# A change to a kernel

A Trainium2 kernel in raw Bass. Each change is traced through the code before it is run; then its result is given, and at the end why.

## The inputs

From the reference program:

~~~python
D_MODEL = 1024
BATCH = 1
SEQ = 512
DEPTH = 2
DEC_BATCH = 8
DEC_SEQ = 16
PAST_LEN = 256
CHUNK = 64
N_A = DEPTH // 2
N_B = DEPTH - N_A
HEAD_A = 64
H_A = D_MODEL // HEAD_A
LORA_DECAY = 64
LORA_AAA = 64
LORA_GATE = 128
HEAD_B = 64
H_B = D_MODEL // HEAD_B
D_B = H_B * HEAD_B
D_FF = -(-8 * D_MODEL // (3 * 256)) * 256
QBLK = 128
RMS_EPS = 1e-5
GN_EPS = 64e-5
SCALE = HEAD_B ** -0.5
F32 = jnp.float32
kernel_name = 'rwkv7_fox_yoco_stream_step'
_drawn_inputs = setup_inputs
def setup_inputs(seed: int = 0) -> dict:
    key = jax.random.key(seed)
    ks = iter(jax.random.split(key, 48))
    nrm = lambda shape, scale: scale * jax.random.normal(next(ks), shape, jnp.float32)
    uni = lambda shape, lo, hi: jax.random.uniform(next(ks), shape, jnp.float32, lo, hi)
    D = D_MODEL
    return {
        'x_prompt': nrm((BATCH, SEQ, D), 1.0),
        'x_sample': nrm((DEC_BATCH, DEC_SEQ, D), 1.0),
        'state_shift': nrm((N_A, DEC_BATCH, D), 1.0),
        'state_wkv': nrm((N_A, DEC_BATCH, H_A, HEAD_A, HEAD_A), 0.5),
        'cache_k': nrm((DEC_BATCH, PAST_LEN, H_B, HEAD_B), 1.0),
        'cache_v': nrm((DEC_BATCH, PAST_LEN, H_B, HEAD_B), 1.0),
        'cache_logf': jax.nn.log_sigmoid(uni((DEC_BATCH, PAST_LEN, H_B), 1.0, 4.0)),
        'ln1_g': 1.0 + nrm((DEPTH, D), 0.02),
        'ln2_g': 1.0 + nrm((DEPTH, D), 0.02),
        'w_gate': nrm((DEPTH, D, D_FF), D ** -0.5),
        'w_up': nrm((DEPTH, D, D_FF), D ** -0.5),
        'w_down': nrm((DEPTH, D_FF, D), D_FF ** -0.5),
        'mu': uni((N_A, 6, D), 0.0, 1.0),
        'w_r': nrm((N_A, D, D), D ** -0.5),
        'w_k': nrm((N_A, D, D), D ** -0.5),
        'w_v': nrm((N_A, D, D), D ** -0.5),
        'w_o': nrm((N_A, D, D), D ** -0.5),
        'w0': uni((N_A, D), -5.0, 1.0),
        'w1': nrm((N_A, D, LORA_DECAY), D ** -0.5),
        'w2': nrm((N_A, LORA_DECAY, D), 0.1 * LORA_DECAY ** -0.5),
        'a0': nrm((N_A, D), 0.5),
        'a1': nrm((N_A, D, LORA_AAA), D ** -0.5),
        'a2': nrm((N_A, LORA_AAA, D), 0.1 * LORA_AAA ** -0.5),
        'g1': nrm((N_A, D, LORA_GATE), D ** -0.5),
        'g2': nrm((N_A, LORA_GATE, D), LORA_GATE ** -0.5),
        'k_k': 0.85 + nrm((N_A, D), 0.02),
        'k_a': 1.0 + nrm((N_A, D), 0.02),
        'r_k': nrm((N_A, H_A, HEAD_A), 0.1),
        'lnx_g': 1.0 + nrm((N_A, D), 0.02),
        'lnx_b': nrm((N_A, D), 0.02),
        'kv_g': 1.0 + nrm((D,), 0.02),
        'w_kvf': nrm((D, 2 * D_B + H_B), D ** -0.5),
        'b_f': uni((H_B,), 1.0, 4.0),
        'w_q': nrm((N_B, D, D_B), D ** -0.5),
        'w_ob': nrm((N_B, D_B, D), D_B ** -0.5),
        'final_g': 1.0 + nrm((D,), 0.02),
    }
def setup_inputs(seed=0):
    import zlib
    import numpy as np
    out = dict(_drawn_inputs(seed))
    spreads = {}
    factors = {'ln2_g': 2.987,
     'w1': 8.0,
     'w2': 8.0,
     'k_k': 8.794,
     'k_a': 2.703,
     'lnx_g': 4.817,
     'lnx_b': 4.442,
     'kv_g': 2.771,
     'final_g': 8.655,
     'cache_k': 3.299,
     'cache_v': 2.954,
     'cache_logf': 8.0}
    for name, (base, spread) in spreads.items():
        noise = np.random.default_rng([zlib.crc32(name.encode()), seed]).standard_normal(out[name].shape)
        drawn = base * np.exp(spread * noise) if base else spread * noise
        out[name] = __import__('jax').numpy.asarray(drawn.astype(out[name].dtype))
    for name, factor in factors.items():
        out[name] = (out[name] * factor).astype(out[name].dtype)
    return out
~~~

## The kernel

This version passes the check below. Parts that the changes do not touch are left out, as marked.

~~~python
import numpy as np
D = 1024
P = 128
NF = D // P
TP = 512
NS = 8
TS = 16
T = TP + NS * TS
HALF = T // 2
NT = T // P
NPT = TP // P
HD = 64
NH = D // HD
PAST = 256
# ... lines 15 to 31 stand in the diff
def tables():
    t = np.zeros((P, TABLE_W), np.float32)
    def put(name, a):
        lo, hi = TABLE[name]
        t[:, lo:hi] = a
    row, col = np.arange(P)[:, None], np.arange(P)[None, :]
# ... lines 38 to 52 stand in the diff
    keep[TP::TS] = 0
    put("keep", keep[None, :])
# ... lines 55 to 70 left out
def chunk_stream():
# ... lines 72 to 75 left out
    def ffn(layer):
        out, at = [], 0
        for part, tiles in enumerate(FFT):
# ... lines 79 to 84 left out
    s += [("w_kv", n, full) for n in range(2 * D // CW)] + [("w_f", 0, NF * P)]
# ... lines 86 to 92 stand in the diff
    GAMMA = float(np.exp(-0.5))
    start = 16512
    class Space:
        def __init__(self, at, end):
            self.at, self.end = at, end
        def __call__(self, name, shape, dt=F32, rows=P):
            size = 4 * int(np.prod(shape))
            assert self.at + size <= self.end, (name, self.at + size - self.end)
            t = nc.alloc_sbuf_tensor_at(name, [rows, *shape], dt, offset=self.at)
# ... lines 102 to 108 stand in the diff
    rk_heads = fixed("rk_heads", [NF, 2])
    b_f = fixed("b_f", [1])
# ... lines 111 to 117 left out
    r_t = fixed("r_t", [NF, T])
# ... lines 119 to 141 left out
    first = Space(work_at, rings_at)
# ... lines 143 to 148 left out
    early = Space(rkv_at, rkv_end)
# ... lines 150 to 152 left out
    rec = Space(rkv_end, 229344)
    gram = rec("gram", [2, 2, NT, 4, P])
    sig_w = rec("sig_w", [T])
    gate_a = rec("gate_a", [T])
    c_sum = rec("c_sum", [T])
    c_mid = rec("c_mid", [T])
    tmp_q = rec("tmp_q", [T])
    e_neg = rec("e_neg", [T])
    kk = rec("kk", [T])
    bk = rec("bk", [2, T])
# ... lines 163 to 169 left out
    state_p = rec("state_p", [2, HD])
    state_s = rec("state_s", [NS, HD])
    state_d = rec("state_d", [2, HD])
    u_pre = rec("u_pre", [2, HD])
# ... lines 174 to 180 stand in the diff
        return Space(rings_at + part, 229344)
# ... lines 182 to 191 stand in the diff
    past_k = past("past_k", [2, NF, PAST])
# ... lines 193 to 216 left out
    prob_t = ring5("prob_t", [2, TP])
    o_sample = ring5("o_sample", [NF, NS * TS])
# ... lines 219 to 224 stand in the diff
        return vec[:, n, k:k + 1]
    ident = tab("ident")
    def pair_of(bank, rows=P, n=HALF):
# ... lines 228 to 231 left out
    def S(name):
        if name not in semaphores:
            semaphores[name] = nc.alloc_semaphore(name)
        return semaphores[name]
# ... lines 236 to 238 left out
    def take(key, bank, width=1):
        waits = sorted({owner[b] for b in range(bank, bank + width) if owner[b] is not None})
        place[key] = (bank, uses[bank], waits)
        uses[bank] += 1
        for b in range(bank, bank + width):
            owner[b] = (bank, uses[bank])
    def claim(pe, key):
        for bank, n in place[key][2]:
            pe.wait_ge(bank_read[bank], n)
        return place[key][0]
    def fill(mm, key):
        mm.then_inc(bank_filled[place[key][0]], 1)
    def filled(eng, key):
        bank, n, _ = place[key]
        eng.wait_ge(bank_filled[bank], n + 1)
        return bank
    def read(ins, key):
        ins.then_inc(bank_read[place[key][0]], 1)
    def emptied(eng, key):
        bank, n, _ = place[key]
        eng.wait_ge(bank_read[bank], n + 1)
    def emptied_at(*key):
        bank, n, _ = place[key]
        return bank_read[bank], n + 1
    def filled_at(*key):
        bank, n, _ = place[key]
# ... lines 265 to 267 left out
    for n, (w, i, _) in enumerate(stream):
        first_of.setdefault(w, n)
    C_R, C_L, C_K, C_V, C_O = (first_of[w] for w in ("w_r", "w_lora", "w_k", "w_v", "w_o"))
    C_KV, C_F, C_Q, C_OB = (first_of[w] for w in ("w_kv", "w_f", "w_q", "w_ob"))
    C_GU = [[first_of[f"w_gate{l}"], first_of[f"w_gate{l}"] + FFT[0] + 2 * D // CW] for l in (0, 1)]
    C_DN = [[first_of[f"w_down{l}{p}"] for p in (0, 1)] for l in (0, 1)]
    def lin_plan(c, n=4):
        for q in range(n):
# ... lines 276 to 286 stand in the diff
        take(("rms", 1 + 2 * l), 6, 2)
        for part, tiles in enumerate(FFT):
# ... lines 289 to 300 left out
    for c in range(C_V, C_O):
        lin_plan(c, 3)
        if c == C_V:
            take(("zw", 0), 0, 2)
            take(("za", 0), 2, 2)
# ... lines 306 to 312 stand in the diff
            STEPS[3 * (n + 1) + j].append((step, n))
    for k, step, hh in ((4, "s_from", 0), (6, "s_pre", 0), (7, "s_u", 0), (9, "s_out", 0),
                        (10, "s_state", 0), (13, "s_state", 1)):
        STEPS[k].append((step, hh))
    def tile_of(f):
        return 0 <= f < NF
    for i in ROUNDS:
        if i == NF + 1:
            for q in range(4):
                take(("lin", C_O, q), q)
# ... lines 323 to 342 stand in the diff
            if tile_of(i - 2) and k == 1:
# ... lines 344 to 365 left out
    ITEMS = [("s", s, half) for s in range(NS) for half in range(2)] + [("p", hd, n) for hd in range(NH) for n in range(NPT)]
# ... lines 367 to 383 left out
    USERS = ["r", "w", "a", "g", "k", "v", "o", "ffn0", "kv", "q", "ob", "ffn1"]
# ... lines 385 to 403 left out
    chunk_end = {C_L: filled_at("low", 2)}
    for c in list(range(C_R, C_L)) + list(range(C_K, C_V)) + list(range(C_O, C_O + 4)) + list(range(C_KV, C_KV + 4)) \
            + list(range(C_Q, C_Q + 4)) + list(range(C_OB, C_OB + 4)):
        chunk_end[c] = filled_at("lin", c, 3)
    for c in list(range(C_V, C_O)) + list(range(C_KV + 4, C_KV + 8)):
        chunk_end[c] = filled_at("lin", c, 2)
    chunk_end[C_F] = filled_at("f")
    for l in (0, 1):
        for part, tiles in enumerate(FFT):
# ... lines 413 to 453 left out
        hi, lo = chunk_views(c)
# ... lines 455 to 464 left out
        hi, lo = chunk_views(c)
# ... lines 466 to 482 left out
        hi, lo = chunk_views(c)
# ... lines 484 to 508 left out
    def pe_pair(pe, key, c, width, user, m0=0):
        pe.wait_ge(S("w_lo_made"), c + 1)
        hi, lo = chunk_views(c, NF, width)
        xh, xl = x_of(user)
        bank = claim(pe, key)
# ... lines 514 to 524 left out
        before = [u for u in USERS[:use[user]] if x_of(u)[0] is x_of(user)[0]]
# ... lines 526 to 554 left out
        bank = claim(pe, ("rms", j))
# ... lines 556 to 564 left out
        bank = filled(dve, ("rms", j))
# ... lines 566 to 587 left out
        for part, tiles in enumerate(FFT):
# ... lines 589 to 612 left out
        for part, tiles in enumerate(FFT):
# ... lines 614 to 641 left out
        for part, tiles in enumerate(FFT):
# ... lines 643 to 676 left out
        bank = filled(dve, key)
# ... lines 678 to 733 left out
        key = ("low", m)
        bank = filled(act, key)
# ... lines 736 to 783 left out
        for hh in range(2):
# ... lines 785 to 841 left out
    def first_half(ap, m, second=False):
        v = ap.rearrange("p (b c) -> p b c", c=2 * m) if len(ap.shape) == 2 else ap.rearrange("p u (b c) -> p u b c", c=2 * m)
        lo, hi = (m, 2 * m) if second else (0, m)
        return v[:, :, lo:hi] if len(ap.shape) == 2 else v[:, :, :, lo:hi]
    def flat_pair(bank, n=T):
        return ps[:, bank:bank + 2, :].rearrange("p b n -> p (b n)")[:, 0:n]
    def rec_free(eng):
        eng.wait_ge(*chunk_end[C_O - 1])
        for q in range(3):
            emptied(eng, ("lin", C_O - 1, q))
        eng.wait_ge(S("shift_stored"), 16)
# ... lines 853 to 870 stand in the diff
                pe_merge(pe, i, k)
# ... lines 872 to 881 left out
        for key, p0 in ((("zw", f), 0), (("za", f), 64)):
# ... lines 883 to 887 left out
    def pe_norms(pe, f):
        pe.wait_ge(S("kk_squared"), f + 1)
        bank = claim(pe, ("ss", f))
# ... lines 891 to 906 stand in the diff
        for t in range(NT):
            mm = pe.matmul(ps[:, bank, 2 * t:2 * t + 2], k_t[:, f, t * P:(t + 1) * P], rk_heads[:, f, :], start=True, stop=True)
        fill(mm, ("bonus", f))
        for j in range(3):
            bank = claim(pe, ("bk_tok", f, j))
            for n in range(2 * j, min(2 * j + 2, NT)):
                for q in range(2):
                    at = (n % 2 * 2 + q) * P
# ... lines 915 to 952 stand in the diff
            pe.wait_ge(S("state_s_in"), 16 * (f + 1))
        for step, n in STEPS[k]:
            ts = slice(n * P, (n + 1) * P)
            if step == "pre":
# ... lines 957 to 963 stand in the diff
            elif step == "u":
# ... lines 965 to 969 left out
            elif step == "out":
                emptied(pe, ("u", f, n))
                bank = claim(pe, ("state", f, n))
                pe.matmul(ps[:, bank, 0:P], bk_tok[:, b, n, 0, :], u_tok[:, :, :], start=True, stop=False)
# ... lines 974 to 980 stand in the diff
                    mm = pe.matmul(out, score(f, hh, n, "br"), u_tok[:, hh, :], start=False, stop=hh == 1)
# ... lines 982 to 989 left out
            elif step == "s_pre":
                emptied(pe, ("s_from", f))
# ... lines 992 to 998 stand in the diff
# ... lines 999 to 1004 left out
            elif step == "s_out":
                emptied(pe, ("s_u", f))
# ... lines 1007 to 1013 stand in the diff
# ... lines 1014 to 1042 left out
    def act_rec(act, i, chain):
        if tile_of(i + 1):
            act_sigmoids(act, i + 1)
        f = i - 2
# ... lines 1047 to 1052 stand in the diff
            bank = filled(act, ("bonus", f))
# ... lines 1054 to 1056 left out
            for j in range(3):
                bank = filled(act, ("bk_tok", f, j))
                nt = min(2, NT - 2 * j)
# ... lines 1060 to 1067 stand in the diff
                act_prepare(act, i + 1, k, chain)
# ... lines 1069 to 1077 left out
        for key, dst_t, n in ((("zw", f), sig_w, 0), (("za", f), gate_a, 1)):
            bank = filled(act, key)
            read(act.activation(halves(dst_t[:, :]), pair_of(bank), ACT.Exp, scale=-1.0, bias=neg_w0a0[:, n, f:f + 1]), key)
    def act_roots(act, f, done, chain):
# ... lines 1082 to 1088 left out
        if done is not None and tile_of(done):
# ... lines 1090 to 1104 stand in the diff
                bank = filled(act, ("u", f, n))
# ... lines 1106 to 1125 left out
    def act_prepare(act, f, k, chain):
# ... lines 1127 to 1131 left out
        elif k == 8:
# ... lines 1133 to 1146 stand in the diff
            pool.memset(state_p[:, :, :], 0.0).then_inc(S("state_zeroed"), 1)
# ... lines 1148 to 1151 left out
        if tile_of(f):
            pool.wait_ge(S("k_decayed"), f + 1)
            pool.tensor_tensor(k_t[:, f, :], r_t[:, f, :], k_t[:, f, :], MUL).then_inc(S("rk_made"), 1)
# ... lines 1155 to 1166 stand in the diff
                    pool.wait_ge(S("spread_used"), f + 1)
# ... lines 1168 to 1170 left out
                pool.tensor_tensor(spread[:, 1, :, :], v_of(f, SAMPLE, hh).unsqueeze(1).broadcast_to([P, NS, HD]),
                                   tab("stream").unsqueeze(2).broadcast_to([P, NS, HD]), MUL).then_inc(S("v_spread_made"), 1)
# ... lines 1173 to 1185 left out
    def pool_prepare(pool, f, k, chain):
        if k == 3:
            pool.wait_ge(S("kk_root"), f + 1)
            pool.tensor_tensor(kk[:, :], kk[:, :], tmp_q[:, :], MUL).then_inc(S("kk_normed"), 1)
        elif k == 12:
            pool.wait_ge(S("kk_normed"), f + 1)
            pool.wait_ge(S("gate_a_made"), f + 1)
            pool.tensor_tensor(tmp_q[:, :], kk[:, :], gate_a[:, :], MUL).then_inc(S("kk_a_made"), 1)
# ... lines 1194 to 1200 left out
            pool.tensor_tensor(bk[:, 1, :], k_t[:, f, :], e_neg[:, :], MUL).then_inc(S("k_decayed"), 1)
        elif k == 14:
# ... lines 1203 to 1230 stand in the diff
# ... lines 1231 to 1253 left out
    def dve_normed(dve, f):
        groups = k_t[:, f, :].rearrange("p (g i) -> p g i", i=HD)
        dve.wait_ge(S("std_made"), f + 1)
        dve.tensor_tensor(groups, groups, stats[:, 1, :].unsqueeze(2).broadcast_to([P, 2 * NT, HD]), MUL).then_inc(S("y_normed"), 1)
    def dve_keys(dve, f):
        if f:
            dve.wait_ge(S("a_made"), f)
        dve.tensor_scalar(kk[:, :], k_t[:, f, :], col("k_k", f), None, MUL).then_inc(S("kk_made"), 1)
    def dve_norms(dve, f):
        if f:
            dve.wait_ge(S("b_made"), f)
        bank = filled(dve, ("ss", f))
        read(dve.tensor_scalar(halves(tmp_q[:, :]), pair_of(bank), 1e-24, None, MAX), ("ss", f))
    def dve_one_plus(dve, f, chain):
        emptied(dve, ("zw", f))
# ... lines 1269 to 1288 stand in the diff
            x = sig_w[:, (k - 1) * part:k * part]
            ins = dve.reciprocal(x, x)
            if k == 4:
                chain.mark(ins)
        elif k == 5:
            chain.wait()
            if f:
                dve.wait_ge(S("r_made"), f)
            chain(dve.tensor_tensor_scan(c_sum[:, :], tab("keep"), sig_w[:, :], 0.0, MUL, ADD))
# ... lines 1298 to 1308 left out
        elif 7 <= k <= 10:
            x = gate_a[:, (k - 7) * part:(k - 6) * part]
            ins = dve.reciprocal(x, x)
            if k == 10:
                ins.then_inc(S("gate_a_made"), 1)
        elif k == 14:
# ... lines 1315 to 1318 left out
            dve.tensor_tensor(bk[:, 0, :], tmp_q[:, :], e_neg[:, :], MUL).then_inc(S("b_made"), 1)
        elif k == 15:
            dve.wait_ge(S("kk_normed"), f + 1)
# ... lines 1322 to 1350 stand in the diff
                bank = filled(dve, ("pre", f, n))
# ... lines 1352 to 1359 left out
            elif step == "out":
# ... lines 1361 to 1363 left out
                for hh in range(2):
                    rows = slice(hh * HD, (hh + 1) * HD)
                    ins = dve.scalar_tensor_tensor(state_p[rows, hh, :], ps[rows, bank, rows], decays[rows, f % 3, n:n + 1],
# ... lines 1367 to 1436 left out
        bank = claim(pe, ("score", i))
# ... lines 1438 to 1457 left out
        key = out_key(i)
        opens = i < NSI or (i - NSI) % (2 * NPT) == 0
        bank = claim(pe, key) if opens else place[key][0]
# ... lines 1461 to 1547 left out
        bank = filled(dve, ("f",))
# ... lines 1549 to 1624 left out
        dve.tensor_scalar(q_head[:, a % 2, :], query_t[:, a // 2, 0:TP], tab("head")[:, a % 2:a % 2 + 1], HD ** -0.5, MUL, MUL)
        dve.tensor_scalar(c_key_h[:, a % 2, :], c_key[:, 0:TP], tab("head_row", 2 * NH)[:, a:a + 1], None, MUL) \
           .then_inc(S("q_head_made"), 1)
    def pool_fox(pool, chain):
# ... lines 1629 to 1632 left out
        for s in range(NS):
            if s:
                filled(pool, ("score", 2 * s - 1))
            for pp in range(2):
                for half in range(2):
                    at = half * 4 * P + pp * TS
                    v = q_stream[pp * HD:(pp + 1) * HD, at:at + 4 * (P + 2 * TS)].rearrange("p (a b) -> p a b", a=4)[:, :, 0:TS]
                    ins = pool.tensor_scalar(v, query_t[pp * HD:(pp + 1) * HD, 4 * half:4 * half + 4, TP + s * TS:TP + (s + 1) * TS],
                                             HD ** -0.5, 1.0, MUL, MUL)
            ins.then_inc(S("q_stream_made"), 1)
    def store_state_p(sp, f):
        for hh in range(2):
            rows = slice(hh * HD, (hh + 1) * HD)
            sp.dma_start(dst["state_p"][f, rows, :], state_p[rows, hh, :]).then_inc(S("state_p_stored"), 16)
    block = nc.Block()
    with block:
        @block.sync
        def _(sp):
            early = TABLE["ones"][1]
            sp.dma_start(table[:, 0:early], src["table"][:, 0:early]).then_inc(S("ones_in"), 16)
            for n in range(NF // 2):
                sp.dma_start(h[:, 2 * n:2 * n + 2, :], src["x"][:, 2 * n:2 * n + 2, :]).then_inc(S(f"x{n}_in"), 16)
            sp.dma_start(vec[:, :, :], src["vec"]).then_inc(S("vectors_in"), 16)
# ... lines 1656 to 1662 stand in the diff
            for c in range(2, C_O):
                load_chunk(sp, c)
            mixes_used(sp)
            for f in range(2):
                if f:
# ... lines 1668 to 1673 stand in the diff
                    sp.wait_ge(S("low_wa2_in"), 16 * (f + 2))
                    sp.dma_start(low_wa2[:, f % 2, :], src["low_wa2"][f + 2]).then_inc(S("low_wa2_in"), 16)
# ... lines 1676 to 1679 left out
                sp.dma_start(low_g2[:, f % 2, :], src["low_g2"][f]).then_inc(S("low_g2_in"), 16)
# ... lines 1681 to 1683 left out
                if f:
                    sp.wait_ge(S("state_s_made"), f)
# ... lines 1686 to 1694 stand in the diff
            emptied(sp, ("state", NF - 1, NPT - 1))
# ... lines 1696 to 1865 left out
    state_p = o["state_p"].reshape(NF, 2, HD, HD).transpose(0, 1, 3, 2).reshape(1, 1, NH, HD, HD)
# ... lines 1867 to 1873 left out
def kernel(**inputs):
# ... lines 1875 to 1878 left out
    packed = pack_inputs(inputs)
    arrays, src, dst = {}, {}, {}
    for name, a in packed.items():
        arrays[f"in_{name}"] = a
        src[name] = nc.dram_tensor(f"in_{name}", a.shape, mybir.dt.from_np(a.dtype), kind="ExternalInput").ap()
    for name, shape in OUTPUTS.items():
        dst[name] = nc.dram_tensor(f"out_{name}", shape, mybir.dt.float32, kind="ExternalOutput").ap()
# ... lines 1886 to 1888 left out
~~~

## The check

Each version is built for the chip and then run in the instruction-level simulator with its race detector on. The run must end, and the outputs must be finite and agree with the reference within bounds. A version can fail by a data race, a semaphore race, a deadlock, NaN or inf, wrong values, a read of memory that it has not written, or a refusal by the build. The simulator fills memory that was never written with NaN and refuses most reads of bytes that still belong to an earlier tile. The race detector takes semaphore waits and drains, with what follows from them, as order. Queue order serves between TensorE's matmuls and transposes, except in the row-tile case below; on another engine it does not order a compute instruction's write after an earlier compute instruction's read, whatever the distance. It also counts as data races, when nothing orders them, two engines on one PSUM bank and 32-partition quadrant, reads included; two matmuls from different row tiles of one tiling mode into one bank and quadrant; and two Pool instructions in which different Q7 cores both read or both write the same 16 partitions, the cores being counted from each operand's start partition. A wait on an engine's compute instruction covers its earlier compute instructions. Most reads of SBUF or PSUM bytes last written under another tensor's name are refused, padding included.

## Change 1, to the kernel above

~~~diff
--- before.py
+++ after.py
@@ -15,17 +15,19 @@
 FFT = (12, 10)
 CW = 256
 EXT = TP + 1 + NS * (TS + 1)
-LEVELS = (2, 4, 8, 16, 32, 64)
-SAMPLE_LEVELS = 3
+LEVELS = (1, 2, 4, 8, 16, 32, 64)
+SAMPLE_LEVELS = 4
 TABLE = {}
 _at = 0
-for _name, _n in (("ident", P), ("ones", P), ("head_ones", P), ("strict_p", P), ("incl_p", P), ("strict_s", P),
-                  ("incl_s", P), ("pair", P), ("level", 64 * len(LEVELS)), ("keep", T), ("causal", P),
+for _name, _n in (("ident", P), ("ones", P), ("head_ones", P), ("mask_p", 3 * P), ("mask_s", 3 * P),
+                   ("keep", T), ("causal", P),
                   ("stream", NS), ("head", 2), ("is_q", 1), ("is_k", 1), ("neg_k", 1),
-                  ("head_row", NH), ("eps_gn", 1), ("log_shift", 1)):
+                  ("head_row", NH), ("eps_gn", 1), ("log_shift", 1),
+                  ("even", P), ("level", 64 * len(LEVELS))):
     TABLE[_name] = (_at, _at + _n)
     _at += _n
 TABLE_W = _at
+MERGE_AT = TABLE["even"][0]
 VECTORS = ("ln1_0", "ln1_1", "ln2_0", "ln2_1", "mu0", "mu1", "mu2", "mu3", "mu4", "mu5", "w0", "a0", "k_k", "k_a",
            "r_k", "kv_g", "final_g", "lnx_g", "lnx_b")
 NV = len(VECTORS)
@@ -38,15 +40,14 @@
     put("ident", row == col)
     put("ones", 1.0)
     put("head_ones", row // HD == col // HD)
-    put("strict_p", row < col)
-    put("incl_p", row <= col)
-    put("strict_s", (row < col) & (row // TS == col // TS))
-    put("incl_s", (row <= col) & (row // TS == col // TS))
-    put("pair", (row % 2 == 0) & (col == row + 1))
+    same = row // TS == col // TS
+    put("mask_p", np.concatenate([row > col, row <= col, row < col], 1))
+    put("mask_s", np.concatenate([(row > col) & same, (row <= col) & same, (row < col) & same], 1))
+    put("even", col == 2 * (row % HD))
     lv = np.zeros((P, len(LEVELS), P // 2))
+    half = np.arange(P // 2)[None, :]
     for n, m in enumerate(LEVELS):
-        first = np.array([c for c in range(P) if c % (2 * m) < m])[None, :]
-        lv[:, n] = (row // (2 * m) == first // (2 * m)) & (row % (2 * m) >= m)
+        lv[:, n] = row % HD // m == half // m
     put("level", lv.reshape(P, -1))
     keep = np.ones(T)
     keep[0:TP:P] = 0
@@ -86,7 +87,7 @@
     s += [("w_q", n, full) for n in range(D // CW)] + [("w_ob", n, full) for n in range(D // CW)]
     return s + ffn(1)
 def build(nc, src, dst):
-    from concourse import mybir
+    from concourse import bass, mybir
     F32, F32R = mybir.dt.float32, mybir.dt.float32r
     ALU, ACT, AX = mybir.AluOpType, mybir.ActivationFunctionType, mybir.AxisListType
     MUL, ADD, SUB, MAX = ALU.mult, ALU.add, ALU.subtract, ALU.max
@@ -102,7 +103,7 @@
             self.at += (size + 31) // 32 * 32
             return t
     fixed = Space(start, 229344)
-    table = fixed("table", [TABLE_W])
+    table = fixed("table", [MERGE_AT])
     vec = fixed("vec", [NV, NF])
     neg_w0a0 = fixed("neg_w0a0", [2, NF])
     one_minus_ka = fixed("one_minus_ka", [NF])
@@ -174,7 +175,7 @@
     u_tok = rec("u_tok", [2, HD])
     su_pre = rec("su_pre", [2, HD])
     su_tok = rec("su_tok", [2, HD])
-    ar = rec("ar", [2, 2, T])
+    ra = rec("ra", [2, 2, T])
     assert rec.at <= rings_at
     slot_size = 4 * NF * CW
     def in_ring(part):
@@ -182,10 +183,11 @@
     ring0 = in_ring(0)
     s_ar = ring0("s_ar", [2, 2, NS * TS])
     s_from = ring0("s_from", [2, 2, NS * TS], rows=HD)
-    inv_n = ring0("inv_n", [2, NT, P])
+    inv_n = ring0("inv_n", [NT, P])
     inv_t = in_ring(2 * slot_size - 4 * 2 * NT * P)("inv_t", [2, 2, NT, P])
     bk_tok = in_ring(4 * slot_size - 4 * 2 * NT * P)("bk_tok", [2, NT, 2, P])
-    off = in_ring(4 * slot_size + 4 * 2 * NT * P)("off", [2, 2, NT, P])
+    off = in_ring(4 * slot_size + 4 * 2 * NT * P)("off", [2, NT, HD])
+    merge_tab = in_ring(4 * slot_size + 4 * 2 * NT * P + 4 * 2 * NT * HD)("merge_tab", [TABLE_W - MERGE_AT])
     key_t = Space(rkv_at, rkv_end)("key_t", [NF, T])
     query_t = Space(rkv_at + 4 * NF * T, rkv_end)("query_t", [NF, T])
     past = Space(rkv_end, arena_at)
@@ -219,6 +221,8 @@
     ps = nc.alloc_psum_tensor("ps", [P, 8, 512], F32)
     def tab(name, rows=P):
         lo, hi = TABLE[name]
+        if lo >= MERGE_AT:
+            return merge_tab[0:rows, lo - MERGE_AT:hi - MERGE_AT]
         return table[0:rows, lo:hi]
     def col(name, k):
         n = VECTORS.index(name)
@@ -276,11 +280,12 @@
             take(("lin", c, q), (c % 2) * 4 + q)
     MIXES = (("r", 0), ("w", 1), ("a", 4), ("g", 5), ("k", 2), ("v", 3))
     SAMPLE = NT - 1
-    GROUPS = ((0, 0), (0, 1), (1, 0), (1, 1))
+    PARTS = range(2)
+    R_OF, A_OF = 0, 1
     def slot(t):
         return (t + 1) % NT
-    def group_slots(g, n):
-        if GROUPS[g][1]:
+    def part_slots(part, n):
+        if part:
             return 3, NT
         return (0 if n < SAMPLE_LEVELS else 1), 3
     def ffn_plan(l):
@@ -306,7 +311,8 @@
         if c == C_V + 1:
             take(("ss", 0), 6, 2)
     ROUNDS = range(NF + 2)
-    SLOTS = 3 * len(LEVELS)
+    PHASES = [("off", 0), ("add", 0)] + [(ph, n) for n in range(1, len(LEVELS)) for ph in ("inv", "off", "add")]
+    SLOTS = len(PHASES)
     STEPS = {k: [] for k in range(SLOTS)}
     for n in range(NPT):
         for j, step in enumerate(("pre", "u", "out")):
@@ -323,20 +329,25 @@
         if tile_of(i + 1):
             take(("zw", i + 1), 4, 2)
             take(("za", i + 1), 6, 2)
-        for hh in range(2):
-            if tile_of(i):
-                for u in range(NT):
-                    take(("gram", i, hh, u), (hh * NT + u) % 4)
-            if tile_of(i + 1) and hh == 0:
-                take(("ss", i + 1), 6, 2)
+        if tile_of(i):
+            for u in range(NT):
+                for hh in range(2):
+                    take(("gram", i, hh, u), (2 * u + hh) % 4)
+        if tile_of(i + 1):
+            take(("ss", i + 1), 6, 2)
         if tile_of(i):
             take(("bonus", i), 4)
             for j in range(3):
                 take(("bk_tok", i, j), 4 + (j + 1) % 2)
         for k in range(SLOTS):
             if tile_of(i):
-                for g in range(len(GROUPS)):
-                    take((("inv", "off", "add")[k % 3], i, g, k // 3), g)
+                phase, n = PHASES[k]
+                for part in PARTS:
+                    if phase == "add":
+                        for hh in range(2):
+                            take(("add", i, part, hh, n), 2 * part + hh)
+                    else:
+                        take((phase, i, part, n), 2 * part + (phase == "off"))
             if tile_of(i - 2) and k == 0:
                 take(("y_t", i - 2), 4, 2)
                 take(("sv_t", i - 2), 6, 2)
@@ -853,18 +864,18 @@
     def mixes_used(eng):
         eng.wait_ge(S("x_lo_made"), 8 * use["v"] + NF)
     def score(f, hh, u, which):
-        return gram[:, f % 2, hh, slot(u), ("ba", "br", "ka", "kr").index(which), :]
+        return gram[:, f % 2, hh, slot(u), ("ab", "br", "kr", "ka").index(which), :]
     def v_of(f, n, hh):
         return v_tok[:, n, f * P + hh * HD:f * P + (hh + 1) * HD]
     def pe_rec(pe, i):
         if tile_of(i + 1):
             pe_logits(pe, i + 1)
-        for hh in range(2):
-            if tile_of(i):
-                pe_grams(pe, i, hh)
-            if tile_of(i + 1) and hh == 0:
-                pe_norms(pe, i + 1)
         if tile_of(i):
+            pe_grams(pe, i, 0, 3)
+        if tile_of(i + 1):
+            pe_norms(pe, i + 1)
+        if tile_of(i):
+            pe_grams(pe, i, 3, NT)
             pe_by_token(pe, i)
         for k in range(SLOTS):
             if tile_of(i):
@@ -891,16 +902,24 @@
         for b in range(2):
             mm = pe.matmul(ps[:, bank + b, 0:HALF], tab("head_ones"), e_neg[:, b * HALF:(b + 1) * HALF], start=True, stop=True)
         fill(mm, ("ss", f))
-    def pe_grams(pe, f, hh):
-        for made in ("a_made", "r_made", "b_made", "k_decayed"):
-            pe.wait_ge(S(made), f + 1)
-        rows = slice(hh * HD, (hh + 1) * HD)
-        for u in range(NT):
-            bank = claim(pe, ("gram", f, hh, u))
-            for q in range(2):
-                mm = pe.matmul(ps[:, bank, 256 * q:256 * (q + 1)].rearrange("p (a t) -> p a t", a=2), bk[rows, q, u * P:(u + 1) * P],
-                               ar[rows, f % 2, :, u * P:(u + 1) * P], start=True, stop=True)
-            fill(mm, ("gram", f, hh, u))
+    def pe_grams(pe, f, u0, u1):
+        if u0 == 0:
+            for made in ("a_made", "r_made", "b_made", "k_decayed"):
+                pe.wait_ge(S(made), f + 1)
+        for u in range(u0, u1):
+            at = slice(u * P, (u + 1) * P)
+            banks = [claim(pe, ("gram", f, hh, u)) for hh in range(2)]
+            for hh, bank in enumerate(banks):
+                rows = slice(hh * HD, (hh + 1) * HD)
+                pe.matmul(ps[:, bank, 0:P], ra[rows, f % 2, A_OF, at], bk[rows, 0, at], start=True, stop=True)
+            for hh, bank in enumerate(banks):
+                rows = slice(hh * HD, (hh + 1) * HD)
+                pe.matmul(ps[:, bank, P:2 * P], bk[rows, 0, at], ra[rows, f % 2, R_OF, at], start=True, stop=True)
+            for hh, bank in enumerate(banks):
+                rows = slice(hh * HD, (hh + 1) * HD)
+                mm = pe.matmul(ps[:, bank, 2 * P:4 * P].rearrange("p (a t) -> p a t", a=2), bk[rows, 1, at],
+                               ra[rows, f % 2, :, at], start=True, stop=True)
+                fill(mm, ("gram", f, hh, u))
     def pe_by_token(pe, f):
         pe.wait_ge(S("rk_made"), f + 1)
         bank = claim(pe, ("bonus", f))
@@ -915,38 +934,54 @@
                     mm = pe.transpose(ps[:, bank, at:at + P], bk[:, q, n * P:(n + 1) * P], ident)
             fill(mm, ("bk_tok", f, j))
     def pe_merge(pe, f, k):
-        n, m = k // 3, LEVELS[k // 3]
-        for g, (hh, _) in enumerate(GROUPS):
-            u0, u1 = group_slots(g, n)
-            if k % 3 == 0:
-                if n:
-                    emptied(pe, ("add", f, g, n - 1))
-                else:
-                    pe.wait_ge(S("inv_grown"), 2 * f + hh + 1)
-                key = ("inv", f, g, n)
+        phase, n = PHASES[k]
+        m = LEVELS[n]
+        for part in PARTS:
+            u0, u1 = part_slots(part, n)
+            if phase == "inv":
+                if n == 1:
+                    pe.wait_ge(S("inv_seeded"), f + 1)
+                for hh in range(2):
+                    emptied(pe, ("add", f, part, hh, n - 1))
+                key = ("inv", f, part, n)
                 bank = claim(pe, key)
                 for u in range(u0, u1):
-                    mm = pe.transpose(ps[:, bank, (u - u0) * P:(u - u0 + 1) * P], inv_t[:, f % 2, hh, u, :], ident)
-            elif k % 3 == 1:
-                emptied(pe, ("inv", f, g, n))
-                key = ("off", f, g, n)
+                    mm = pe.transpose(ps[:, bank, (u - u0) * P:(u - u0 + 1) * P], first_half(inv_t[:, f % 2, :, u, :], m), ident)
+                fill(mm, key)
+            elif phase == "off":
+                if n == 0:
+                    for u in range(u0, u1):
+                        for hh in range(2):
+                            emptied(pe, ("gram", f, hh, (u + NT - 1) % NT))
+                key = ("off", f, part, n)
                 bank = claim(pe, key)
                 for u in range(u0, u1):
-                    mm = pe.matmul(ps[:, bank, (u - u0) * 64:(u - u0 + 1) * 64].rearrange("p (b c) -> p b c", c=m),
-                                   gram[:, f % 2, hh, u, 0, :], first_half(inv_n[:, hh, u, :], m), start=True, stop=True)
+                    for hh in range(2):
+                        t = first_half(inv_t[:, f % 2, hh, u, :], m, True) if n else first_half(ident, m, True)
+                        out = ps[hh * HD:(hh + 1) * HD, bank, (u - u0) * HD:(u - u0 + 1) * HD]
+                        mm = pe.matmul(out.rearrange("p (b c) -> p b c", c=m), first_half(gram[:, f % 2, hh, u, 0, :], m), t,
+                                       start=True, stop=True)
+                fill(mm, key)
             else:
-                emptied(pe, ("off", f, g, n))
-                key = ("add", f, g, n)
-                bank = claim(pe, key)
+                if n:
+                    emptied(pe, ("inv", f, part, n))
+                elif f == 0:
+                    pe.wait_ge(S("merge_tab_in"), 16)
+                emptied(pe, ("off", f, part, n))
+                banks = [claim(pe, ("add", f, part, hh, n)) for hh in range(2)]
                 for u in range(u0, u1):
-                    mm = pe.matmul(ps[:, bank, (u - u0) * 64:(u - u0 + 1) * 64].rearrange("p (b c) -> p b c", c=m),
-                                   off[:, n % 2, hh, u, :], first_half(inv_t[:, f % 2, hh, u, :], m, True), start=True, stop=True)
-            fill(mm, key)
+                    for hh, bank in enumerate(banks):
+                        rows = slice(hh * HD, (hh + 1) * HD)
+                        mm = pe.matmul(ps[:, bank, (u - u0) * HD:(u - u0 + 1) * HD], inv_n[rows, u, :] if n else tab("even")[rows],
+                                       off[rows, n % 2, u, :], start=True, stop=True)
+                        if u == u1 - 1:
+                            fill(mm, ("add", f, part, hh, n))
     def pe_states(pe, f, k):
         b = f % 2
         if k == 3:
-            for g in range(len(GROUPS)):
-                emptied(pe, ("add", f, g, len(LEVELS) - 1))
+            for part in PARTS:
+                for hh in range(2):
+                    emptied(pe, ("add", f, part, hh, len(LEVELS) - 1))
             for j in range(3):
                 emptied(pe, ("bk_tok", f, j))
             pe.wait_ge(S("state_zeroed"), f + 1)
@@ -957,7 +992,7 @@
                 if n:
                     emptied(pe, ("state", f, n - 1))
                 bank = claim(pe, ("pre", f, n))
-                pe.matmul(ps[:, bank, 0:P], ar[:, b, 0, ts], state_p[:, :, :], start=True, stop=False)
+                pe.matmul(ps[:, bank, 0:P], ra[:, b, A_OF, ts], state_p[:, :, :], start=True, stop=False)
                 for hh in range(2):
                     mm = pe.matmul(ps[:, bank, hh * HD:(hh + 1) * HD], score(f, hh, n, "ka"), v_of(f, n, hh), start=False, stop=hh == 1)
                 fill(mm, ("pre", f, n))
@@ -974,7 +1009,7 @@
                 mm = pe.matmul(ps[:, bank, 0:P], bk_tok[:, b, n, 1, :], v_tok[:, n, f * P:(f + 1) * P], start=False, stop=True)
                 fill(mm, ("state", f, n))
                 bank = claim(pe, ("y", f, n))
-                pe.matmul(ps[:, bank, 0:P], ar[:, b, 1, ts], state_p[:, :, :], start=True, stop=False)
+                pe.matmul(ps[:, bank, 0:P], ra[:, b, R_OF, ts], state_p[:, :, :], start=True, stop=False)
                 for hh in range(2):
                     out = ps[:, bank, hh * HD:(hh + 1) * HD]
                     pe.matmul(out, score(f, hh, n, "kr"), v_of(f, n, hh), start=False, stop=False)
@@ -992,7 +1027,7 @@
                 bank = claim(pe, ("s_pre", f))
                 for hh in range(2):
                     out = ps[:, bank, hh * HD:(hh + 1) * HD]
-                    pe.matmul(out, s_from[:, hh, 0, :], ident[0:HD, 0:HD], start=True, stop=False)
+                    pe.matmul(out, s_from[:, hh, A_OF, :], ident[0:HD, 0:HD], start=True, stop=False)
                     mm = pe.matmul(out, score(f, hh, SAMPLE, "ka"), v_of(f, SAMPLE, hh), start=False, stop=True)
                 fill(mm, ("s_pre", f))
             elif step == "s_u":
@@ -1007,7 +1042,7 @@
                 bank = claim(pe, ("s_out", f))
                 for hh in range(2):
                     out = ps[:, bank, hh * HD:(hh + 1) * HD]
-                    pe.matmul(out, s_from[:, hh, 1, :], ident[0:HD, 0:HD], start=True, stop=False)
+                    pe.matmul(out, s_from[:, hh, R_OF, :], ident[0:HD, 0:HD], start=True, stop=False)
                     pe.matmul(out, score(f, hh, SAMPLE, "kr"), v_of(f, SAMPLE, hh), start=False, stop=False)
                     mm = pe.matmul(out, score(f, hh, SAMPLE, "br"), su_tok[:, hh, :], start=False, stop=True)
                 fill(mm, ("s_out", f))
@@ -1047,6 +1082,8 @@
         if tile_of(f):
             act.wait_ge(S("y_centred"), f + 1)
             act.activation(r_t[:, f, :], k_t[:, f, :], ACT.Square).then_inc(S("y_squared"), 1)
+        if tile_of(i):
+            act_seeds(act, i)
         act_roots(act, i + 1, i - 2, chain)
         f = i
         if tile_of(f):
@@ -1060,8 +1097,8 @@
                 read(act.activation(bk_tok[:, f % 2, 2 * j:2 * j + nt, :, :],
                                     ps[:, bank, 0:2 * nt * P].rearrange("p (t q n) -> p t q n", t=nt, q=2), ACT.Copy), ("bk_tok", f, j))
         for k in range(SLOTS):
-            if tile_of(i) and k % 3 == 0:
-                act_blocks(act, i, k // 3)
+            if tile_of(i) and PHASES[k][0] == "inv":
+                act_blocks(act, i, PHASES[k][1])
             if tile_of(i - 1):
                 act_states(act, i - 1, k)
             if tile_of(i + 1):
@@ -1090,15 +1127,15 @@
             act.activation(stats[:, 1, :], stats[:, 1, :], ACT.Exp, scale=-0.5).then_inc(S("std_made"), 1)
         if tile_of(f):
             act.activation(tmp_q[:, :], tmp_q[:, :], ACT.Exp, scale=-0.5, bias=tab("log_shift")).then_inc(S("kk_root"), 1)
+    def act_seeds(act, f):
+        act.activation(inv_t[:, f % 2, :, :, 0:P:2].rearrange("p h u c -> p (h u) c"),
+                       ident[:, 0:P:2].unsqueeze(1).broadcast_to([P, 2 * NT, HD]), ACT.Copy).then_inc(S("inv_seeded"), 1)
     def act_blocks(act, f, n):
-        for g, (hh, _) in enumerate(GROUPS):
-            key = ("inv", f, g, n)
+        for part in PARTS:
+            key = ("inv", f, part, n)
             bank = filled(act, key)
-            u0, u1 = group_slots(g, n)
-            into, new = inv_n[:, hh, u0:u1, :], ps[:, bank, 0:(u1 - u0) * P].rearrange("p (u c) -> p u c", c=P)
-            if n:
-                into, new = first_half(into, LEVELS[n - 1]), first_half(new, LEVELS[n - 1])
-            read(act.activation(into, new, ACT.Copy), key)
+            u0, u1 = part_slots(part, n)
+            read(act.activation(inv_n[:, u0:u1, :], ps[:, bank, 0:(u1 - u0) * P].rearrange("p (u c) -> p u c", c=P), ACT.Copy), key)
     def act_states(act, f, k):
         for step, n in STEPS[k]:
             if step == "u":
@@ -1133,14 +1170,12 @@
             act.activation(c_sum[:, :], c_sum[:, :], ACT.Exp, scale=-GAMMA)
             act.activation(decays[:, f % 3, :], decays[:, f % 3, :], ACT.Exp, scale=-GAMMA).then_inc(S("decays_made"), 1)
     def pool_rec(pool, i, chain):
-        if i == 0:
-            chain(pool.memset(off[:, :, :, :, :], 0.0))
         f = i - 1
         if tile_of(f):
             if f:
                 filled(pool, ("s_from", f - 1))
             for hh in range(2):
-                ins = pool.tensor_scalar(s_ar[:, hh, :, :], ar[:, f % 2, :, TP:T], tab("head")[:, hh:hh + 1], 1.0, MUL, MUL)
+                ins = pool.tensor_scalar(s_ar[:, hh, :, :], ra[:, f % 2, :, TP:T], tab("head")[:, hh:hh + 1], 1.0, MUL, MUL)
             ins.then_inc(S("s_ar_made"), 1)
             if f:
                 pool.wait_ge(S("state_p_stored"), 32 * f)
@@ -1155,12 +1190,6 @@
         for k in range(SLOTS):
             if tile_of(i + 1) and k < 12:
                 pool_prepare(pool, i + 1, k, chain)
-            if tile_of(i) and k % 3 == 2:
-                n, m = k // 3, LEVELS[k // 3]
-                for hh in range(2):
-                    filled(pool, ("add", i, 2 * hh + 1, n))
-                    pool.memset(first_half(off[:, n % 2, hh, (0 if n < SAMPLE_LEVELS else 1):NT, :], m), 0.0) \
-                        .then_inc(S("off_cleared"), 1)
             if tile_of(i - 1) and k in (6, 11):
                 f, hh = i - 1, int(k == 11)
                 if hh:
@@ -1203,28 +1232,26 @@
             if f >= 2:
                 filled(pool, ("y", f - 2, NPT - 1))
                 pool.wait_ge(S("s_ar_made"), f - 1)
-            pool.tensor_tensor(ar[:, f % 2, 1, :], r_t[:, f, :], c_mid[:, :], MUL).then_inc(S("r_made"), 1)
+            pool.tensor_tensor(ra[:, f % 2, R_OF, :], r_t[:, f, :], c_mid[:, :], MUL).then_inc(S("r_made"), 1)
     def dve_rec(dve, i, chain):
         if tile_of(i + 1):
             dve_keys(dve, i + 1)
         if tile_of(i - 2):
             dve_centre(dve, i - 2, chain)
         if tile_of(i):
-            dve_grams(dve, i, 0)
+            dve_grams(dve, i, 0, 3)
         if tile_of(i - 2):
             dve_variance(dve, i - 2)
         if tile_of(i + 1):
             dve_norms(dve, i + 1)
         if tile_of(i):
-            dve_grams(dve, i, 1)
-            dve_pairs(dve, i, 0, chain)
-            dve_pairs(dve, i, 1, chain)
+            dve_grams(dve, i, 3, NT)
         if tile_of(i - 2):
             dve_normed(dve, i - 2)
         if tile_of(i + 1):
             dve_one_plus(dve, i + 1, chain)
         for k in range(SLOTS):
-            if tile_of(i) and k % 3:
+            if tile_of(i) and PHASES[k][0] != "inv":
                 dve_merge(dve, i, k)
             if tile_of(i - 2) and k < 2:
                 dve_output(dve, i - 2, k)
@@ -1269,20 +1296,17 @@
         emptied(dve, ("za", f))
         dve.tensor_scalar(sig_w[:, :], sig_w[:, :], 1.0, None, ADD)
         chain(dve.tensor_scalar(gate_a[:, :], gate_a[:, :], 1.0, None, ADD))
-    def dve_grams(dve, f, hh):
-        lo = {True: TABLE["strict_p"][0], False: TABLE["strict_s"][0]}
-        for u in range(NT):
-            key = ("gram", f, hh, u)
-            bank = filled(dve, key)
-            mask = table[:, lo[u < NPT]:lo[u < NPT] + 2 * P].unsqueeze(1).broadcast_to([P, 2, 2 * P])
-            read(dve.tensor_tensor(gram[:, f % 2, hh, slot(u), :, :].rearrange("p (k q) t -> p k (q t)", k=2),
-                                   ps[:, bank, :].rearrange("p (k n) -> p k n", k=2), mask, MUL), key)
-    def dve_pairs(dve, f, hh, chain):
-        for u in range(NT):
-            emptied(dve, ("gram", f, hh, u))
-        t = inv_t[:, f % 2, hh, :, :]
-        chain(dve.tensor_tensor(t, gram[:, f % 2, hh, :, 0, :], tab("pair").unsqueeze(1).broadcast_to([P, NT, P]), MUL))
-        dve.tensor_tensor(t, t, ident.unsqueeze(1).broadcast_to([P, NT, P]), ADD).then_inc(S("inv_grown"), 1)
+    def gram_masks(name):
+        a = tab(name)
+        return bass.AP(a.tensor, a.offset, [list(a.ap[0]), [P, 2], [P, 2], [1, P]])
+    def dve_grams(dve, f, u0, u1):
+        for u in range(u0, u1):
+            for hh in range(2):
+                key = ("gram", f, hh, u)
+                bank = filled(dve, key)
+                read(dve.tensor_tensor(gram[:, f % 2, hh, slot(u), :, :].rearrange("p (k q) t -> p k q t", k=2),
+                                       ps[:, bank, :].rearrange("p (k q t) -> p k q t", k=2, q=2),
+                                       gram_masks("mask_p" if u < NPT else "mask_s"), MUL), key)
     def dve_prepare(dve, f, k, chain):
         part = T // 4
         if 1 <= k <= 4:
@@ -1322,29 +1346,34 @@
             if f >= 2:
                 filled(dve, ("pre", f - 2, NPT - 1))
                 dve.wait_ge(S("s_ar_made"), f - 1)
-            dve.scalar_tensor_tensor(ar[:, f % 2, 0, :], kk[:, :], -1.0, c_sum[:, :], MUL, MUL).then_inc(S("a_made"), 1)
+            dve.scalar_tensor_tensor(ra[:, f % 2, A_OF, :], kk[:, :], -1.0, c_sum[:, :], MUL, MUL).then_inc(S("a_made"), 1)
     def dve_merge(dve, f, k):
-        n, m = k // 3, LEVELS[k // 3]
-        if f == 0 and k == 1:
-            dve.wait_ge(S("pool_step"), 1)
-        for g, (hh, part) in enumerate(GROUPS):
-            u0, u1 = group_slots(g, n)
-            if k % 3 == 1:
-                key = ("off", f, g, n)
+        phase, n = PHASES[k]
+        m = LEVELS[n]
+        for part in PARTS:
+            u0, u1 = part_slots(part, n)
+            if phase == "off":
+                key = ("off", f, part, n)
+                if f == 0 and n == 0:
+                    dve.wait_ge(S("merge_tab_in"), 16)
                 bank = filled(dve, key)
-                if part == 0 and (f or n >= 2):
-                    dve.wait_ge(S("off_cleared"), 2 * (len(LEVELS) * f + n - 2) + hh + 1)
-                lm = tab("level")[:, 64 * n:64 * (n + 1)].rearrange("p (b c) -> p b c", c=m).unsqueeze(1) \
-                    .broadcast_to([P, u1 - u0, 64 // m, m])
-                read(dve.tensor_tensor(first_half(off[:, n % 2, hh, u0:u1, :], m),
-                                       ps[:, bank, 0:(u1 - u0) * 64].rearrange("p (u b c) -> p u b c", u=u1 - u0, c=m), lm, MUL), key)
+                lm = tab("level")[:, 64 * n:64 * (n + 1)].unsqueeze(1).broadcast_to([P, u1 - u0, 64])
+                read(dve.tensor_tensor(off[:, n % 2, u0:u1, :], ps[:, bank, 0:(u1 - u0) * 64].rearrange("p (u c) -> p u c", c=64),
+                                       lm, MUL), key)
             else:
-                key = ("add", f, g, n)
-                bank = filled(dve, key)
-                z = first_half(inv_t[:, f % 2, hh, u0:u1, :], m, True)
-                if n:
-                    emptied(dve, ("add", f, g, n - 1))
-                read(dve.tensor_tensor(z, z, ps[:, bank, 0:(u1 - u0) * 64].rearrange("p (u b c) -> p u b c", u=u1 - u0, c=m), ADD), key)
+                if n == 1:
+                    dve.wait_ge(S("inv_seeded"), f + 1)
+                for hh in range(2):
+                    key = ("add", f, part, hh, n)
+                    bank = filled(dve, key)
+                    z = first_half(inv_t[:, f % 2, hh, u0:u1, :], m, True)
+                    before = z
+                    if n:
+                        emptied(dve, ("add", f, part, hh, n - 1))
+                    else:
+                        before = first_half(ident, m, True).unsqueeze(1).broadcast_to([P, u1 - u0, 64 // m, m])
+                    read(dve.tensor_tensor(z, before, ps[:, bank, 0:(u1 - u0) * 64].rearrange("p (u b c) -> p u b c", u=u1 - u0, c=m),
+                                           ADD), key)
     def dve_states(dve, f, k, chain):
         for step, n in STEPS[k]:
             if step == "pre":
@@ -1656,7 +1685,7 @@
             sp.dma_start(shift_tab[:, :, :], src["shift"]).then_inc(S("shift_tab_in"), 16)
             load_chunk(sp, 0)
             sp.dma_start(b_f[0:2 * NH, :], src["b_f"]).then_inc(S("tables_in"), 16)
-            sp.dma_start(table[:, early:], src["table"][:, early:]).then_inc(S("tables_in"), 16)
+            sp.dma_start(table[:, early:], src["table"][:, early:MERGE_AT]).then_inc(S("tables_in"), 16)
             load_chunk(sp, 1)
             sp.wait_ge(S("shift_out_made"), 1)
             sp.dma_start(dst["shift"], shift_out[:, :, :]).then_inc(S("shift_stored"), 16)
@@ -1668,6 +1697,8 @@
                     sp.wait_ge(S("low_wa2_in"), 16 * f)
                 sp.dma_start(low_wa2[:, f, :], src["low_wa2"][f]).then_inc(S("low_wa2_in"), 16)
             sp.dma_start(state_s[:, :, :], src["state"][0]).then_inc(S("state_s_in"), 16)
+            sp.wait_ge(*chunk_end[C_O - 1])
+            sp.dma_start(merge_tab[:, :], src["table"][:, MERGE_AT:]).then_inc(S("merge_tab_in"), 16)
             for f in range(NF):
                 if f + 2 < NF:
                     filled(sp, ("za", f))
@@ -1686,9 +1717,9 @@
                     sp.dma_start(dst["state_s"][f - 1], state_s[:, :, :]).then_inc(S("state_s_stored"), 16)
                     sp.wait_ge(S("state_s_stored"), 16 * f)
                     sp.dma_start(state_s[:, :, :], src["state"][f]).then_inc(S("state_s_in"), 16)
-            for g in range(len(GROUPS)):
-                emptied(sp, ("add", NF - 1, g, len(LEVELS) - 1))
-            sp.wait_ge(S("off_cleared"), 2 * len(LEVELS) * NF)
+            for part in PARTS:
+                for hh in range(2):
+                    emptied(sp, ("add", NF - 1, part, hh, len(LEVELS) - 1))
             load_chunk(sp, C_O)
             filled(sp, ("bk_tok", NF - 1, 2))
             sp.dma_start(h[:, :, :], src["x"]).then_inc(S("x_again_in"), 16)
~~~

### Trace

1. Hunks in diff order.
   - Constants: `LEVELS` gains 1, `SAMPLE_LEVELS` is 4. `mask_p`, `mask_s` and `even` replace `strict_*`, `incl_*` and `pair`. `even` and `level` move to the table's tail at `MERGE_AT`.
   - `tables()` fills the new masks; `bass` is imported; `table` is narrowed.
   - `ar` becomes `ra` (R at 0, A at 1). `inv_n` loses its head axis, `off` becomes [2, NT, 64], `merge_tab` is new in the ring, and `tab` redirects to it.
   - Plan: `GROUPS` becomes `PARTS`, `PHASES` has 20 slots, gram banks are `(2u+hh)%4`, inv/off banks `2*part`/`2*part+1`, add banks `2*part+hh`.
   - PE: `pe_grams` by token range, `pe_merge` rewritten, state steps renamed.
   - ACT: `act_seeds` and semaphore `inv_seeded`; `act_blocks` copies whole tiles.
   - Pool: the memset of `off` and all `off_cleared` work is removed, with `filled(pool, ("add", ...))`.
   - DVE: `dve_pairs` removed, `gram_masks` added, merge rewritten, the `pool_step` wait dropped.
   - SP: `merge_tab` load after `chunk_end[C_O - 1]`; final waits renamed.

2. Gram layout and masks. Bank columns 0:P hold A stationary, b moving: [a-token, b-token], "ab". P:2P is "br". 2P:4P has k stationary and `ra[..., :, at]` moving, R then A: "kr", "ka". The tuple in `score` is ("ab","br","kr","ka"). `gram_masks` steps P for both k and q, so (0,0),(0,1),(1,0),(1,1) select blocks 0,1,1,2: row>col, row<=col, row<=col, row<col. These match, and blocks 0 to 2 stay inside 3P.

3. Is the merge algebra right? With A = ab, `inv_t` must be the transpose of (I-A)^-1. At level m, off = ab[:, first]^T · inv_t[:, second]; the second columns still hold only their own m-block. So off[s,t'] = A^T X2^T, with s compressed to b*m+c at partition hh*64+s. `level` keeps `row % HD // m == half // m`, the same pair. `inv_n[hh*64+s', :]` is the transpose of the first columns, so add gives X1^T A^T X2^T in the second columns. At m=1, off is A's odd-row, even-column entry, `even` maps s' to row 2s', and the result adds to odd columns of `ident`. Even columns come from `act_seeds`. Levels 1,2,4,8 reach 16 for the sample tile; 1 to 64 reach 128. It closes.

4. Slots. `slot(4)=0`; part 0 takes slots 0..2 while n<4, then 1..2; part 1 takes 3..4. Inv uses at most 384 columns, the others 192, within a bank. For slot 0 the off wait names tile `(0+4)%5=4`; for slot 4, tile 3. Correct.

5. Row tiles. Gram u=0 uses banks 0,1, u=1 banks 2,3, u=2 banks 0,1 again, u=4 banks 0,1. Head hh is always on parity hh, so one bank gets one row tile. Add has the same parity. Off contracts all 128 partitions and writes the heads to different column tiles of one bank, which the Trainium skill's PSUM page permits; `start=True` clears bits of its own quadrants and nothing accumulates. Full-row inv and off enter a bank only after `claim` waits for the last reader, so mixing with half-row matmuls is ordered.

6. One level traced, n=1. PE waits `inv_seeded`, both heads' `add` at n=0, claims bank 0, transposes columns 0,1 mod 4. ACT writes `inv_n`. Off claims bank 1 (its add hh=1 already read) and reads columns 2,3 mod 4: seeds and n=0 adds, both waited for. Add waits `inv` and `off` emptied, claims banks 0 and 1. DVE adds in place after its own n=0 add is emptied and `inv_seeded` has come. For n=0, `off` then `add` needs no seed.

7. Buffer reuse. `inv_n` is single: ACT rewrites it after filled("inv", n), which PE issues after the adds of n-1 were emptied. `off` alternates by n, and 7 levels make n=6 and the next tile's n=0 share half 0. DVE writes that half after filled("off", f+1, part, 0), a PE instruction later than tile f's last add. Covered.

8. `act_seeds(i)` overwrites `inv_t[i%2]`, read by tile i-2. ACT in round i-1 waits filled("u", i-2, 3) at k=13, after s_u at k=7 on PE. For round 0 the bytes were weight ring: is there an order? `act_sigmoids(act, 1)` precedes it and waits filled("zw", 1), a PE fill after the chunks below C_O. DVE's n=0 writes touch odd columns only; ACT's touch even ones.

9. Did Pool's removed waits order anything else?
   - `s_ar` reads `ra` of tile f with no `a_made` wait. For f≥1, filled("s_from", f-1) is PE work of round f after `pe_grams(f)`, which waited `a_made` and `r_made`. For f=0 in round 1, Pool earlier waited `kk_root`≥2 at k=3 of round 0. That root needs `dve_norms(1)`, which follows `dve_grams(0,...)` on DVE, and those waited for PE fills after `a_made` and `r_made`. Closed.
   - `bk[:, 1]` for tile i+1 is rewritten by Pool while PE's grams and `bk_tok` transposes of tile i read it. The preparation at k=12 waits `gate_a_made`, incremented by DVE at k=10 after merge fills from PE's slot loop, which follow `pe_by_token(i)`. Closed.

10. Is `off` initialised without the memset? DVE writes every column of `u0:u1` on 128 partitions, from two full 64-partition outputs. Yes. The DVE wait on `pool_step` is dropped with it; any absolute use in left-out lines is not shown.

11. `merge_tab` bytes. `slot_size` is 8192. `bk_tok` spans 27648..37888, `off` 37888..40448, `merge_tab` 40448..42752; the old `off` ran to 48128, so it fits in ring space already borrowed. SP writes after PE's fill of chunk C_O-1, so PE has read every older chunk, and their low-part makers preceded PE. Readers: DVE waits `merge_tab_in` before `level`, PE before `even`. SP's final `add` waits cover both before C_O loads. `table` is filled up to MERGE_AT by the trimmed DMA.

12. Deadlock? SP now stops before its f loop until PE ends the V chunks. Those need low_wa2 of tile 0, issued earlier; loop items such as low_g2 are not shown to feed a chunk. PE and DVE both place grams 0..2, norms, grams 3..4, and u=3 needs only the reads of u=1. Merge slot k depends on earlier slots everywhere.

13. Legality. Stationary operands with two or three free dimensions (`first_half(gram...)`, `first_half(inv_t[:, f % 2, :, u, :], m)`) are new, with counts 64 and 128. SBUF rules put partitions in dim 0, which holds here, and the ISA layout takes several step/count pairs. Whether the builder checks transpose shapes more tightly is not shown. ACT's `(h u)` merges since h steps NT*P. DVE has one PSUM input; PE reads only SBUF.

14. Weighing: no failure was found. The riskiest new access is `act_seeds` into ring bytes in round 0, closed by filled("zw", 1). What remains open is the builder's view of multi-dimensional stationary operands and any left-out use of removed table names. A pass is the forecast.

Verdict before the run: it passes the check (chance of passing: 77 in 100).

### Result

The version was refused by the build.

~~~text
AssertionError: matmul: the stationary operand (lhsT) lowers to [[2560, 128], [640, 2], [4, 32], [1, 2]], which must be a [K, M] pattern with exactly one free dimension (got 4 dims including the partition dim); slice or rearrange lhsT so its free dims merge (the compiler back end: "RHS AP can only have one free dimension")
  line 1801, in build: @block.tensor
  line 1805, in _: pe_rec(pe, i)
  line 882, in pe_rec: pe_merge(pe, i, k)
  line 949, in pe_merge: mm = pe.transpose(ps[:, bank, (u - u0) * P:(u - u0 + 1) * P], first_half(inv_t[:, f % 2, :, u, :], m), ident)
~~~

## Trying a fix

Step 13 left this open. The message's four dims are those of the transpose's input, its stationary operand, at n=1: 128 partitions, [640, 2] for the two heads (640 is NT*P), and [4, 32], [1, 2] for `first_half` with m=2. Only one free dimension is allowed. `first_half(gram[...], m)` in "off" has the same slip for m=2 to 32. This repair supplies plain 128-column stationaries. Full transposes need 768 columns for three tiles of two heads, hence two banks. Full `gram` puts `off` on real rows, so `level` must keep `row % (2 * m) < m` of the same pair. The add then contracts all 128 rows, with `ident` at n=0. Compacting each half first would add copies at every level, so the heads go side by side along the free dimension instead, still one evacuation per part.

~~~diff
--- before.py
+++ after.py
@@ -24,9 +24,9 @@
                   ("stream", NS), ("head", 2), ("is_q", 1), ("is_k", 1), ("neg_k", 1),
                   ("head_row", NH), ("eps_gn", 1), ("log_shift", 1),
-                  ("even", P), ("level", 64 * len(LEVELS))):
+                  ("level", 64 * len(LEVELS))):
     TABLE[_name] = (_at, _at + _n)
     _at += _n
 TABLE_W = _at
-MERGE_AT = TABLE["even"][0]
+MERGE_AT = TABLE["level"][0]
 VECTORS = ("ln1_0", "ln1_1", "ln2_0", "ln2_1", "mu0", "mu1", "mu2", "mu3", "mu4", "mu5", "w0", "a0", "k_k", "k_a",
            "r_k", "kv_g", "final_g", "lnx_g", "lnx_b")
@@ -44,9 +44,8 @@
     put("mask_p", np.concatenate([row > col, row <= col, row < col], 1))
     put("mask_s", np.concatenate([(row > col) & same, (row <= col) & same, (row < col) & same], 1))
-    put("even", col == 2 * (row % HD))
     lv = np.zeros((P, len(LEVELS), P // 2))
     half = np.arange(P // 2)[None, :]
     for n, m in enumerate(LEVELS):
-        lv[:, n] = row % HD // m == half // m
+        lv[:, n] = (row // (2 * m) == half // m) & (row % (2 * m) < m)
     put("level", lv.reshape(P, -1))
     keep = np.ones(T)
@@ -184,9 +183,9 @@
     s_ar = ring0("s_ar", [2, 2, NS * TS])
     s_from = ring0("s_from", [2, 2, NS * TS], rows=HD)
-    inv_n = ring0("inv_n", [NT, P])
+    inv_n = ring0("inv_n", [2, NT, P])
     inv_t = in_ring(2 * slot_size - 4 * 2 * NT * P)("inv_t", [2, 2, NT, P])
     bk_tok = in_ring(4 * slot_size - 4 * 2 * NT * P)("bk_tok", [2, NT, 2, P])
-    off = in_ring(4 * slot_size + 4 * 2 * NT * P)("off", [2, NT, HD])
-    merge_tab = in_ring(4 * slot_size + 4 * 2 * NT * P + 4 * 2 * NT * HD)("merge_tab", [TABLE_W - MERGE_AT])
+    off = in_ring(4 * slot_size + 4 * 2 * NT * P)("off", [2, 2, NT, HD])
+    merge_tab = in_ring(4 * slot_size + 4 * 2 * NT * P + 4 * 4 * NT * HD)("merge_tab", [TABLE_W - MERGE_AT])
     key_t = Space(rkv_at, rkv_end)("key_t", [NF, T])
     query_t = Space(rkv_at + 4 * NF * T, rkv_end)("query_t", [NF, T])
@@ -348,5 +347,5 @@
                             take(("add", i, part, hh, n), 2 * part + hh)
                     else:
-                        take((phase, i, part, n), 2 * part + (phase == "off"))
+                        take((phase, i, part, n), 2 * part + (phase == "off"), 1 + (phase == "inv"))
             if tile_of(i - 2) and k == 0:
                 take(("y_t", i - 2), 4, 2)
@@ -946,6 +945,7 @@
                 key = ("inv", f, part, n)
                 bank = claim(pe, key)
-                for u in range(u0, u1):
-                    mm = pe.transpose(ps[:, bank, (u - u0) * P:(u - u0 + 1) * P], first_half(inv_t[:, f % 2, :, u, :], m), ident)
+                for hh in range(2):
+                    for u in range(u0, u1):
+                        mm = pe.transpose(ps[:, bank + hh, (u - u0) * P:(u - u0 + 1) * P], inv_t[:, f % 2, hh, u, :], ident)
                 fill(mm, key)
             elif phase == "off":
@@ -959,6 +959,7 @@
                     for hh in range(2):
                         t = first_half(inv_t[:, f % 2, hh, u, :], m, True) if n else first_half(ident, m, True)
-                        out = ps[hh * HD:(hh + 1) * HD, bank, (u - u0) * HD:(u - u0 + 1) * HD]
-                        mm = pe.matmul(out.rearrange("p (b c) -> p b c", c=m), first_half(gram[:, f % 2, hh, u, 0, :], m), t,
+                        at = (hh * (u1 - u0) + u - u0) * HD
+                        out = ps[:, bank, at:at + HD]
+                        mm = pe.matmul(out.rearrange("p (b c) -> p b c", c=m), gram[:, f % 2, hh, u, 0, :], t,
                                        start=True, stop=True)
                 fill(mm, key)
@@ -966,13 +967,10 @@
                 if n:
                     emptied(pe, ("inv", f, part, n))
-                elif f == 0:
-                    pe.wait_ge(S("merge_tab_in"), 16)
                 emptied(pe, ("off", f, part, n))
                 banks = [claim(pe, ("add", f, part, hh, n)) for hh in range(2)]
                 for u in range(u0, u1):
                     for hh, bank in enumerate(banks):
-                        rows = slice(hh * HD, (hh + 1) * HD)
-                        mm = pe.matmul(ps[:, bank, (u - u0) * HD:(u - u0 + 1) * HD], inv_n[rows, u, :] if n else tab("even")[rows],
-                                       off[rows, n % 2, u, :], start=True, stop=True)
+                        mm = pe.matmul(ps[:, bank, (u - u0) * HD:(u - u0 + 1) * HD], inv_n[:, hh, u, :] if n else ident,
+                                       off[:, n % 2, hh, u, :], start=True, stop=True)
                         if u == u1 - 1:
                             fill(mm, ("add", f, part, hh, n))
@@ -1136,5 +1134,6 @@
             bank = filled(act, key)
             u0, u1 = part_slots(part, n)
-            read(act.activation(inv_n[:, u0:u1, :], ps[:, bank, 0:(u1 - u0) * P].rearrange("p (u c) -> p u c", c=P), ACT.Copy), key)
+            read(act.activation(inv_n[:, :, u0:u1, :], ps[:, bank:bank + 2, 0:(u1 - u0) * P].rearrange("p h (u c) -> p h u c", c=P),
+                                ACT.Copy), key)
     def act_states(act, f, k):
         for step, n in STEPS[k]:
@@ -1358,6 +1357,7 @@
                     dve.wait_ge(S("merge_tab_in"), 16)
                 bank = filled(dve, key)
-                lm = tab("level")[:, 64 * n:64 * (n + 1)].unsqueeze(1).broadcast_to([P, u1 - u0, 64])
-                read(dve.tensor_tensor(off[:, n % 2, u0:u1, :], ps[:, bank, 0:(u1 - u0) * 64].rearrange("p (u c) -> p u c", c=64),
+                lm = tab("level")[:, 64 * n:64 * (n + 1)].unsqueeze(1).unsqueeze(1).broadcast_to([P, 2, u1 - u0, 64])
+                read(dve.tensor_tensor(off[:, n % 2, :, u0:u1, :],
+                                       ps[:, bank, 0:2 * (u1 - u0) * 64].rearrange("p (h u c) -> p h u c", h=2, c=64),
                                        lm, MUL), key)
             else:
~~~

Every merge stationary is now one contiguous run, and masked rows leave the products unchanged. `off` uses at most 384 columns; `merge_tab` ends at 44800, below the old 48128. The two-bank "inv" key makes "off" wait for ACT's copy, which "add" awaited anyway, so no cycle appears. Risks are the handmade mask pattern, ring bytes written early by `act_seeds`, and left-out users of changed names, all hidden until now behind the build refusal. Chance of passing: 74 in 100.

The patched version passed the check.

The run confirms that the full-width stationary operands build and that the merge values pass; the patched version was not run on a chip. It cures the fault, with seven levels kept. It gives up packing the heads on partitions and the `even` selector, and from n = 1 on "off" claims a bank that ACT must first empty of "inv". "copies at every level" is wrong: at n=0, where m=1, compacting needs none.

## Why change 1 failed

The rule that decides is the builder's, stated in its message: a stationary operand is a [K, M] pattern with one free dimension after merging. The layout with several step/count pairs serves other operands, the moving one among them. Before the change the merge passed whole rows of `inv_t`, `gram` and `off` as stationary operands and used `first_half` only on the moving side and in elementwise work.

On a chip. The build refuses this version, so no program exists and nothing reaches a chip.

The trace in hindsight. Step 13 went wrong. It named the refused operands, "Stationary operands with two or three free dimensions", and answered with "the ISA layout takes several step/count pairs". That general layout was assumed to hold for the stationary operand, and step 14 gave the open question little weight.

The removed lines gave the hint. Their stationary operands were `inv_t[:, f % 2, hh, u, :]`, `gram[:, f % 2, hh, u, 0, :]` and `off[:, n % 2, hh, u, :]`, each a single run. Dropping `hh` from the transpose's input was a warning of its own.

Step 13 did not separate levels either. The `gram` operand merges at m = 1 and 64, while the `inv_t` operand merges at no level, because the head step remains. The algebra of step 3 holds, and the patched version keeps its product while placing the heads differently.

To carry over. When a change moves a strided or multi-block view to the stationary side of a matmul or transpose, lower it to step/count pairs at each level and check that exactly one free dimension remains after merging.
